# A change to a kernel

A Trainium2 kernel in raw Bass. Each change is traced through the code before it is run; then its result is given, and at the end why.

## The inputs

From the reference program:

~~~python
D_MODEL = 2048
BATCH = 1
SEQ = 512
DEPTH = 2
N_HEADS_MLA = 8
QK_NOPE_DIM = 128
QK_ROPE_DIM = 64
V_HEAD_DIM = 128
Q_LORA_RANK = 512
KV_LORA_RANK = 256
D_MLA = N_HEADS_MLA * V_HEAD_DIM
ROPE_THETA = 10000.0
Q_BLOCK = 128
POOL_WINDOWS = (2, 4, 8, 16)
N_POOL_GROUPS = 4
POOL_GROUP_DIM = 128
D_POOL = N_POOL_GROUPS * POOL_GROUP_DIM
N_CONV_HEADS = 4
CONV_HEAD_DIM = 128
D_CONV = N_CONV_HEADS * CONV_HEAD_DIM
CONV_WIDTH = 3
D_MIX = D_MLA + D_POOL + D_CONV
SPLIT_SIZES = (Q_LORA_RANK, KV_LORA_RANK, QK_ROPE_DIM, D_MLA, D_POOL, D_POOL, D_CONV, D_CONV, D_CONV, D_CONV)
D_IN_PROJ = sum(SPLIT_SIZES)
LN_EPS = 1e-5
RMS_EPS = 1e-6
DEEPNORM_ALPHA = (2 * DEPTH) ** 0.25
DEEPNORM_BETA = (8 * DEPTH) ** -0.25
DEPTH_2 = 1
D_MIX_2 = D_MODEL
WIDTH_A = D_MIX_2 // 2
WIDTH_B = D_MIX_2 - WIDTH_A
CHUNK = 128
HEADS_A = 8
DH_A = WIDTH_A // HEADS_A
HEADS_B = 16
DH_B = WIDTH_B // HEADS_B
EPS = 1e-6
D_IN = sum(SPLIT_SIZES_2)
_drawn_inputs = setup_inputs
def setup_inputs(seed=0):
    out = dict(first_inputs(seed))
    for name, value in second_inputs(seed + 1).items():
        if name != "x":
            out[name + "_2"] = value
    return out
def setup_inputs(seed=0):
    import zlib
    import numpy as np
    out = dict(_drawn_inputs(seed))
    spreads = {}
    factors = {'emb_ln_g': 4.664,
     'emb_ln_b': 4.542,
     'q_norm_g': 8.0,
     'kv_norm_g': 8.0,
     'pool_scale': 3.975,
     'b_out': 39.936,
     'ln_g': 3.599,
     'ln_b': 3.256,
     'b_ada_2': 15.752,
     'ln_v_b_2': 64.0,
     'norm_g_2': 2.765,
     'ln_v_g_2': 6.971,
     'b_s_2': 6.475}
    for name, (base, spread) in spreads.items():
        noise = np.random.default_rng([zlib.crc32(name.encode()), seed]).standard_normal(out[name].shape)
        drawn = base * np.exp(spread * noise) if base else spread * noise
        out[name] = __import__('jax').numpy.asarray(drawn.astype(out[name].dtype))
    for name, factor in factors.items():
        out[name] = (out[name] * factor).astype(out[name].dtype)
    return out
~~~

## The kernel

This version passes the check below. Parts that the changes do not touch are left out, as marked.

~~~python
import numpy as np
import concourse.bass as bass
from concourse import mybir
from concourse.alu_op_type import AluOpType as ALU
F32, F32R, BF16, I32 = mybir.dt.float32, mybir.dt.float32r, mybir.dt.bfloat16, mybir.dt.int32
ACT = mybir.ActivationFunctionType
AXX = mybir.AxisListType.X
P = 128
NT = 512
D = 2048
KT = D // P
DEPTH = 2
HEADS, NOPE, ROPE, VDIM = 8, 128, 64, 128
Q_LORA, KV_LORA = 512, 256
QB = NT // P
UNIT = 1024
SLOTS = 4
# ... lines 18 to 20 left out
LN_EPS, RMS_EPS = 1e-5, 1e-6
# ... lines 22 to 29 left out
T_Q = 34
T_KR = 38
IN_TILES = 39
EV_TILES = 38
POS_HEAD = 2 * IN_TILES
# ... lines 35 to 38 left out
B2_HEADS = 16
PAIRS = 8
DH2 = 64
A_HEADS = 8
# ... lines 43 to 49 stand in the diff
B2_UNITS = 2 * B2_STEPS
HB = DEPTH * HEADS
ADA_TILES = 3 * KT
ADA_UNITS = 2 * ADA_TILES
ADA_LAYER = ADA_UNITS // DEPTH
C_QG, C_KVG, C_PS, C_CW, C_BO, C_LG, C_LB = 0, 4, 6, 10, 22, 38, 54
LAYER_COLS = 70
E_G, E_B, E_NG, E_FG, E_BADA, E_BF = 0, 16, 32, 48, 64, 112
EXTRA_COLS = 113
SB0 = 16512
KB = 1024
OFF_XH, OFF_XL, OFF_Y, OFF_G = 0, 32 * KB, 64 * KB, 96 * KB
OFF_RAW, OFF_WH, OFF_WL = 128 * KB, 144 * KB, 160 * KB
OFF_A = 176 * KB
OFF_TAB = 195 * KB
OFF_P = 197 * KB
OFF_T = 202 * KB
# ... lines 67 to 70 left out
def build(nc, layers, extra, stream, wada, wsT, wpool, rows, cond, positions, invf, xT, outT):
    from contextlib import ExitStack
    ctx = ExitStack()
    with ctx:
# ... lines 75 to 81 left out
        def sem(name):
            return ctx.enter_context(nc.semaphore(name))
        XH = at("x_hi", [P, KT, NT], F32R, OFF_XH)
        XL = at("x_lo", [P, KT, NT], F32R, OFF_XL)
        Y = at("x_res", [P, KT, NT], F32, OFF_Y)
        G = at("mix", [P, KT, NT], F32, OFF_G)
        RAW = at("w_raw", [P, SLOTS, UNIT], F32, OFF_RAW)
        WH = at("w_hi", [P, SLOTS, UNIT], F32R, OFF_WH)
        WL = at("w_lo", [P, SLOTS, UNIT], F32R, OFF_WL)
# ... lines 91 to 104 left out
        SQ2 = at("squares2", [P, KT, NT], F32, OFF_XH)
        H32 = at("h_unshifted", [P, KT, NT], F32, OFF_XL)
        VA = at("v_a", [P, QB, WIDTH_A], F32, OFF_A)
        BN = at("bn", [P, QB, 2, 6], F32, OFF_P)
        MV = at("mean_var", [P, QB, 2], F32, OFF_P + 256)
# ... lines 110 to 115 left out
        T0 = at("tmp0", [P, NT], F32, OFF_T)
        U = at("conv_u", [P, NT + TAPS - 1], F32, OFF_P)
        Y1 = at("tmp1", [P, NT], F32, OFF_P + 2 * KB + 512)
        SB = at("shift", [P, NT], F32, OFF_A)
        CT = at("centred", [P, NT], F32, OFF_A + 2 * KB)
        SQ = at("squares", [P, NT], F32, OFF_A + 4 * KB)
# ... lines 122 to 127 stand in the diff
                               ("cols", DEPTH * LAYER_COLS, F32), ("ext_cols", EXTRA_COLS, F32),
                               ("mod_parts", ADA_UNITS, F32), ("stats", 32, F32), ("recips", 16, F32),
                               ("mod", ADA_TILES, F32), ("norm_gain", KT, F32), ("pick", 2 * B2_HEADS, F32R),
                               ("neg_pick1", P, F32R)):
            small[name] = at(name, [P, cols], dt, o)
            if name == "cols":
                assert DEPTH * LAYER_COLS >= P
                small["neg_pick0"] = at("neg_pick0", [P, P], F32R, o)
            o += -(-cols * (2 if dt == BF16 else 4) // 32) * 32
        IDN, ONES, MASK, COL, NP0, EXT, MODP, ST, RC, MOD, NG, PICK, NP1 = small.values()
        NPICK = (NP0, NP1)
        IDB = IDN[:, :].bitcast(BF16)[:, 1::2]
# ... lines 140 to 154 stand in the diff
        def col(l, c):
            return COL[:, bass.ds(l * LAYER_COLS + c, 1)]
        slot_uses = [len(range(s, LAYER_UNITS, SLOTS)) for s in range(SLOTS)]
        def unit(l, pos):
            return pos % SLOTS, l * LAYER_UNITS + pos, l * slot_uses[pos % SLOTS] + pos // SLOTS + 1
# ... lines 160 to 164 left out
        def step_units(l, s):
            if l < B2 and s >= LAYER_UNITS // 2:
# ... lines 167 to 172 stand in the diff
            l, pos, cols = step_units(l, s)
            for n in units:
                slot, before, uses = unit(l, pos + n)
                act.wait_ge(raw_in[slot], 16 * uses)
                if not (isinstance(l, int) and l == 0 and pos + n < SLOTS):
                    act.wait_ge(w_used, freed(l, pos + n))
                nc.scalar.activation(WH[:, slot, :cols[n]], RAW[:, slot, :cols[n]], ACT.Copy).then_inc(w_hi, 1)
        def split_lo(dve, l, s, units=(0, 1)):
            if l == B2 and s >= B2_STEPS:
                return
            l, pos, cols = step_units(l, s)
            for n in units:
                slot, before, uses = unit(l, pos + n)
                dve.wait_ge(w_hi, before + 1)
                nc.vector.tensor_tensor(out=WL[:, slot, :cols[n]], in0=RAW[:, slot, :cols[n]],
                                        in1=WH[:, slot, :cols[n]].bitcast(F32), op=ALU.subtract).then_inc(w_lo, 1)
        def products(out, wh, wl, xh, xl, first, last):
            nc.tensor.matmul(out, wh, xl, start=first, stop=False)
            nc.tensor.matmul(out, wl, xh, start=False, stop=False)
            return nc.tensor.matmul(out, wh, xh, start=False, stop=last)
        block = ctx.enter_context(nc.Block())
        @block.sync
        def _(sp):
            def load(l, pos):
                slot, before, uses = unit(l, pos)
                sp.dma_start(RAW[:, slot, :], stream[bass.ds(before, 1), :, :].rearrange("u p n -> p (u n)"))\
                  .then_inc(raw_in[slot], 16)
# ... lines 200 to 206 stand in the diff
            for pos in range(SLOTS):
                load(0, pos)
            def layer(l):
                for pos in range(SLOTS, LAYER_UNITS + SLOTS):
                    ll, pp = (l, pos) if pos < LAYER_UNITS else (l + 1, pos - LAYER_UNITS)
                    sp.wait_ge(w_lo, freed(ll, pp))
                    load(ll, pp)
            for l in range(DEPTH):
                layer(l)
            for pos in range(SLOTS, B2_UNITS):
                sp.wait_ge(w_lo, freed(B2, pos))
                load(B2, pos)
            for m in range(KT):
                sp.wait_ge(S["fin"], m + 1)
                sp.dma_start(outT[m], Y[:, m, :]).then_inc(S["stored"], 16)
            sp.wait_ge(S["stored"], 16 * KT)
        @block.gpsimd
        def _(pool):
# ... lines 225 to 233 stand in the diff
                                    pattern=[[-1, P]], channel_multiplier=1).then_inc(S["pool_set"], 1)
# ... lines 235 to 243 stand in the diff
                for i in range(QB):
                    pool.wait_ge(S["s_rc"], QB * h8 + i + 1)
                    pi = PR[:, poff(i):poff(i + 1)]
                    nc.gpsimd.tensor_scalar(pi, pi, ST[:, 12 + i:13 + i], None, ALU.mult).then_inc(S["p_norm"], 1)
# ... lines 248 to 253 left out
            def layer(l):
                pool.wait_ge(S["x_lo_s"], KT * (l + 1))
                pool.dma_start(WP[:, :, :], wpool[bass.ds(l, 1), :, :, :].rearrange("u p g n -> p (u g) n"))\
                    .then_inc(S["wpool_in"], 16)
                pool.dma_start(CONDB[:, :], cond.broadcast_to([P, D])).then_inc(S["cond_in"], 16)
# ... lines 259 to 280 left out
            for t in range(QB):
                pool.wait_ge(S["bn_set"], 3 * QB + 2 + t + 1)
# ... lines 283 to 295 left out
            for h in range(B2_HEADS):
                softmax_norm(HB + h)
                if h + 2 < B2_HEADS:
                    neg_pick(h + 2)
        @block.scalar
# ... lines 301 to 320 stand in the diff
            nc.scalar.activation(CS[:, :], T0[:, :], ACT.Sin).then_inc(S["cs_done"], 1)
            for s in range(2):
# ... lines 323 to 329 stand in the diff
                def evac(m, dst, func):
                    split(l, m + 2)
                    act.wait_ge(w_used, step_done(l, m))
                    return nc.scalar.activation(dst, PS[m % 2][:, :], func)
                for m in range(8):
                    evac(T_GATE + m, G[:, m, :], ACT.Silu).then_inc(S["in_ev"], 1)
                    if m == 0:
                        act.wait_ge(S["cond_in"], 16 * (l + 1))
                        nc.scalar.activation(CONDB[:, :], CONDB[:, :], ACT.Silu).then_inc(S["cond_silu"], 1)
                for j in range(GROUPS):
                    m = T_POOL + 2 * j
                    evac(m, G[:, 8 + j, :], ACT.Silu).then_inc(S["in_ev"], 1)
                    evac(m + 1, T0[:, :], ACT.Copy).then_inc(S["in_ev"], 1)
                for j in range(GROUPS):
# ... lines 344 to 347 left out
                    evac(m, T0[:, :], ACT.Copy).then_inc(S["in_ev"], 1)
# ... lines 349 to 435 left out
            def softmax_exp(hh, i, scale):
                act.wait_ge(S["s_nb"], QB * hh + i + 1)
                act.wait_ge(S["p_tr"], QB * hh)
                nc.scalar.activation(PR[:, poff(i):poff(i + 1)], PS[5 - i % 2][:, :P * (i + 1)], ACT.Exp,
                                     bias=ST[:, 4 + i:5 + i], scale=scale,
                                     accum_out=ST[:, 8 + i:9 + i]).then_inc(S["s_exp"], 1)
            def to_mix(l, k, n):
# ... lines 443 to 445 left out
                nc.scalar.activation(XH[:, k, :], G[:, k, :], ACT.Copy).then_inc(S["mix_hi"], 1)
            for l in range(DEPTH):
                layer(l)
            def rms_sd(r):
                act.wait_ge(S["r_v"], r + 1)
# ... lines 451 to 480 stand in the diff
            nc.scalar.activation(TV[0:16, :], U[0:16, 0:NT], ACT.Ln).then_inc(S["f_act"], 1)
            def q_hi(p):
                act.wait_ge(w_used, step_done(B2, T2_PAIR + 4 * p))
                act.wait_ge(S["s_mm"], QB * (HB + 2 * p))
                if p == 0:
                    act.wait_ge(S["sg_mm"], A_HEADS)
                nc.scalar.activation(QNH[:, :], PS[1][:, :], ACT.Copy, scale=Q2_SCALE).then_inc(S["qn_hi"], 1)
# ... lines 488 to 537 left out
            def mix2(k):
                if k >= 8:
                    act.wait_ge(S["pv_out"], HB + 2 * (k - 7))
                nc.scalar.activation(XH[:, k, :], G[:, k, :], ACT.Copy).then_inc(S["mix_hi"], 1)
# ... lines 542 to 554 left out
            half_split(T2_OUT + 2, 1)
            for m in range(KT):
# ... lines 557 to 563 stand in the diff
        def _(dve):
            V = nc.vector
            TT, TS, STT = V.tensor_tensor, V.tensor_scalar, V.scalar_tensor_tensor
            def split(l, s, units=(0, 1)):
                split_lo(dve, l, s, units)
                if l < B2 and 3 <= s <= T_KV + 1:
                    for n in range(ADA_LAYER * (s - 3) // (T_KV - 1), ADA_LAYER * (s - 2) // (T_KV - 1)):
                        ada(l, n)
            def ada(l, n):
                g = ADA_LAYER * l + n
                if n == 0:
                    dve.wait_ge(S["cond_silu"], l + 1)
# ... lines 576 to 582 left out
            dve.wait_ge(S["const_in"], 32)
            n = 0
            def rot(ins):
                nonlocal n
                n += 1
                ins.then_inc(S["rng"], 1)
                dve.wait_ge(S["rng"], n)
# ... lines 590 to 597 left out
            for part in (part1, part2, part3):
                rot(STT(out=posf[:, :], in0=turns[:, :], scalar=-part, in1=posf[:, :], op0=ALU.mult, op1=ALU.add))
            rot(TS(posf[:, :], posf[:, :], ST[:, 2:3], PI_BELOW, ALU.add, ALU.min))
            TS(posf[:, :], posf[:, :], -PI_BELOW, None, ALU.max).then_inc(S["ang"], 1)
            for s in range(2):
                split(0, s)
            def stat(n, k):
# ... lines 605 to 672 stand in the diff
                TT(out=src[96:128, :], in0=src[0:32, :], in1=CS[64:96, :], op=ALU.mult).then_inc(cnt, 1)
                dve.wait_ge(cnt, base + 3)
                return TR[0:ROPE, :], src[64:128, :]
            def layer(l):
                iev = lambda m: EV_TILES * l + m + 1
                def pool_group(j):
                    w = 2 << j
                    step = 32 * l + (0, 5, 12, 21)[j]
                    src = T0
                    for d in range(j + 1):
                        dst, sh = (Y1, U)[d % 2], 1 << d
                        V.tensor_copy(dst[:, 0:sh], src[:, 0:sh]).then_inc(S["pool_step"], 1)
# ... lines 685 to 690 left out
                    STT(out=z[:, w - 1:NT], in0=src[:, w - 1:NT], scalar=1.0 / w, in1=T0[:, w - 1:NT],
                        op0=ALU.mult, op1=ALU.subtract).then_inc(S["pool_step"], 1)
# ... lines 693 to 838 left out
                for m in range(KT):
                    split(l, IN_TILES + HEADS + m + 2)
                    dve.wait_ge(w_used, step_done(l, IN_TILES + HEADS + m))
                    if m == 0:
                        dve.wait_ge(S["res"], KT * (l + 1))
                    TT(out=Y[:, m, :], in0=Y[:, m, :], in1=PS[m % 2][:, :], op=ALU.add).then_inc(S["out_ev"], 1)
                    if m == 1:
                        dve.wait_ge(S["zero"], 2 * (l + 1))
                        stat(l + 1, 0)
# ... lines 848 to 854 stand in the diff
                   in1=PTH[i % 2][:, :P * (i + 1)].bitcast(F32), op=ALU.subtract).then_inc(S["pt_lo"], 1)
# ... lines 856 to 858 left out
            def recip(hh, i):
                dve.wait_ge(S["s_exp"], QB * hh + i + 1)
                V.reciprocal(ST[:, 12 + i:13 + i], ST[:, 8 + i:9 + i]).then_inc(S["s_rc"], 1)
            def row_max(hh, i, scale):
# ... lines 863 to 865 left out
                V.reduce_max(ST[:, i:i + 1], PS[5 - i % 2][:, :P * (i + 1)], axis=AXX).then_inc(S["s_max"], 1)
                dve.wait_ge(S["s_max"], QB * hh + i + 1)
                TS(ST[:, 4 + i:5 + i], ST[:, i:i + 1], -scale, None, ALU.mult).then_inc(S["s_nb"], 1)
            def to_mix(l, n):
                k = MIX_ORDER[n]
                dve.wait_ge(S["mix_hi"], KT * l + n + 1)
                TT(out=XL[:, k, :], in0=G[:, k, :], in1=XH[:, k, :].bitcast(F32), op=ALU.subtract)\
                    .then_inc(S["mix_lo"], 1)
# ... lines 874 to 885 stand in the diff
            h_lo(KT - 1)
            def va_out(j):
# ... lines 888 to 920 stand in the diff
            dve.wait_ge(S["f_step"], 2)
            TT(out=fe, in0=fe, in1=fx, op=ALU.min).then_inc(S["f_step"], 1)
            dve.wait_ge(S["f_act"], 1)
            TS(fw, fe, 1.0, None, ALU.add).then_inc(S["f_step"], 1)
            TS(fx, fx, 0.0, None, ALU.min).then_inc(S["f_step"], 1)
            dve.wait_ge(S["f_step"], 4)
            STT(out=fe, in0=fw, scalar=-1.0, in1=fe, op0=ALU.add, op1=ALU.subtract).then_inc(S["f_step"], 1)
            dve.wait_ge(S["f_act"], 2)
            dve.wait_ge(S["f_step"], 6)
            V.reciprocal(fw, fw).then_inc(S["f_step"], 1)
            TT(out=fx, in0=fx, in1=fl, op=ALU.subtract).then_inc(S["f_step"], 1)
# ... lines 932 to 934 left out
            TT(out=fx, in0=fx, in1=fe, op=ALU.add).then_inc(S["f_step"], 1)
# ... lines 936 to 938 left out
            TS(F2[:, :], CS[:, :], 0.0, None, ALU.mult).then_inc(S["f2_set"], 1)
# ... lines 940 to 1043 left out
            for m in range(KT):
                if m:
                    split(B2, T2_OUT + m + 2)
# ... lines 1047 to 1054 stand in the diff
        @block.tensor
        def _(pe):
            mm = nc.tensor.matmul
# ... lines 1058 to 1078 stand in the diff
                    slot, before, _ = unit(l, 2 * s + half)
                    if n % 8 == 0:
                        pe.wait_ge(w_lo, before + 1)
                    if ready:
                        pe.wait_ge(ready[0], ready[1] + n + 1)
                    last = products(PS[bank][:rows, :], WH[:, slot, col0:col0 + rows], WL[:, slot, col0:col0 + rows],
                                    XH[:, k, :], XL[:, k, :], n == 0, n == KT - 1)
                    if n % 8 == 7:
                        last.then_inc(w_used, 1)
# ... lines 1088 to 1099 stand in the diff
                    if j == 0:
                        pe.wait_ge(S["wpool_in"], 16 * (l + 1))
                    mm(PS[4][:, :], WP[:, j, :], ((U, Y1)[j % 2])[:, 0:NT], start=True, stop=True)\
                        .then_inc(S["pool_mm"], 1)
                def lat_sums(q):
                    n = 2 * l + q
                    pe.wait_ge(S["sq_sum"], 4 * l + (1, 4)[q])
                    for t in range(QB):
                        last = mm(PS[5][:, t:t + 1], T0[:, t * P:(t + 1) * P], ONES[:, 0:1], start=True, stop=True)
                    last.then_inc(S["lat_mm"], 1)
                def lat_bcast(q):
                    n = 2 * l + q
                    pe.wait_ge(S["lat_dg"], QB * (n + 1))
                    for t in range(QB):
# ... lines 1114 to 1122 stand in the diff
                        lat_bcast(0)
                lat_bcast(1)
                def head_proj(h):
                    hh = HEADS * l + h
                    slot, before, _ = unit(l, POS_HEAD + 2 * h)
                    pe.wait_ge(w_lo, before + 1)
# ... lines 1129 to 1144 left out
                    slot, before, _ = unit(l, POS_HEAD + 2 * h + 1)
# ... lines 1146 to 1212 left out
            def pv(hh, i, out, vcols, v_ready):
# ... lines 1214 to 1217 left out
                for j in range(i + 1):
                    c = slice(j * P, (j + 1) * P)
                    last = products(out[:, i * P:(i + 1) * P], VSH[:, j, vcols], VSL[:, j, vcols],
                                    PTH[i % 2][:, c], PTL[i % 2][:, c], j == 0, j == i)
                last.then_inc(S["pv_mm"], 1)
            def attend(hh):
                trans(hh, 0)
                for i in range(QB):
                    if i < QB - 1:
                        trans(hh, i + 1)
# ... lines 1228 to 1239 stand in the diff
            def va_trans(j):
                pe.wait_ge(S["in2_ev"], T2_VA + j + 1)
                pe.wait_ge(S["va_ev"], max(j - 1, 0))
                buf = (T0, Y1)[j % 2]
                for t in range(QB):
                    last = nc.tensor.transpose(PS[2 + j % 2][:, t * P:(t + 1) * P], buf[:, t * P:(t + 1) * P],
                                               IDN[:, :])
                last.then_inc(S["va_tr"], 1)
            def spatial(h):
                pe.wait_ge(S["sg_v"], QB)
                pe.wait_ge(S["ws_set"], 1)
# ... lines 1251 to 1255 left out
            def scores2(hh, i):
# ... lines 1257 to 1270 left out
                mm(out, F2[r, q], pick, start=False, stop=False)
                mm(PS[bank][:, n - P:n], IDB, MASK[:, :], start=False, stop=True).then_inc(S["s_mm"], 1)
# ... lines 1273 to 1275 left out
            def v_transpose2(p):
                pe.wait_ge(S["v_out"], HB + p + 1)
                pe.wait_ge(S["v_lo"], HB + p)
# ... lines 1279 to 1292 stand in the diff
                return {0: [do(scores2, hh, 3)], 2: [do(trans, hh, 0)], 4: [do(trans, hh, 1)],
                        6: [do(pv2, hh, 0), do(trans, hh, 2)], 8: [do(pv2, hh, 1), do(trans, hh, 3)],
                        10: [do(pv2, hh, 2)], 12: [do(pv2, hh, 3)]}
            for p in range(PAIRS):
                s, a = T2_PAIR + 4 * p, HB + 2 * p
                pe.wait_ge(S["in2_ev"], T2_F + p)
                pe.wait_ge(S["v_out"], HB + p)
                tile(B2, s, 1, mid=second_half(a - 1) if p else {})
# ... lines 1301 to 1309 left out
            for m in range(KT):
                if m == 0:
                    pe.wait_ge(S["v_out"], HB + PAIRS)
                elif m == 1:
                    pe.wait_ge(S["in2_ev"], T2_F + PAIRS)
                else:
# ... lines 1316 to 1322 stand in the diff
    c = IN_COLS
    out = [c["g_mla"] + P * m for m in range(8)]
# ... lines 1325 to 1350 left out
            units += tile_units(w_out[l], P * m, order=MIX_ORDER)
    return units
# ... lines 1353 to 1359 stand in the diff
    for p in range(PAIRS):
        for part in ("q", "k", "v_b", "g_b"):
            units += tile_units(w_in, c[part] + P * p)
# ... lines 1363 to 1368 left out
def kernel(**inputs):
# ... lines 1370 to 1383 left out
    half = ROPE // 2
# ... lines 1385 to 1408 left out
~~~

## The check

Each version is built for the chip and then run in the instruction-level simulator with its race detector on. The run must end, and the outputs must be finite and agree with the reference within bounds. A version can fail by a data race, a semaphore race, a deadlock, NaN or inf, wrong values, a read of memory that it has not written, or a refusal by the build. The simulator fills memory that was never written with NaN and refuses most reads of bytes that still belong to an earlier tile.

## Change 1, to the kernel above

~~~diff
--- before.py
+++ after.py
@@ -43,7 +43,7 @@
 WIDTH_A = 1024
 B2 = DEPTH
 Q2_SCALE = DH2 ** -0.5
-T2_U, T2_GA, T2_VA, T2_F = 0, 8, 16, 24
+T2_VA, T2_U, T2_GA, T2_F = 0, 8, 16, 24
 T2_PAIR = 25
 T2_OUT = T2_PAIR + 4 * PAIRS
 B2_STEPS = T2_OUT + KT
@@ -122,6 +122,7 @@
         A1 = at("sum1", [P, NT], F32, OFF_A + 6 * KB)
         A2 = at("sum2", [P, NT], F32, OFF_A + 8 * KB)
         DG = [at("diag0", [P, QB, P], F32, OFF_A + 10 * KB), at("diag1", [P, QB, P], F32, OFF_A + 12 * KB)]
+        NBUF = (CT, SQ, A1, A2)
         small = {}
         o = OFF_SM
         for name, cols, dt in (("ident", P, F32), ("ones", P, F32), ("mask", P, BF16),
@@ -140,15 +141,16 @@
         PS = [ctx.enter_context(nc.psum_tensor(f"bank{i}", [P, NT], F32)) for i in range(8)]
         raw_in = [sem(f"raw_in{s}") for s in range(SLOTS)]
         w_hi, w_lo, w_used = sem("w_hi_s"), sem("w_lo_s"), sem("w_used")
-        names = ("const_in xt_in cols_in wpool_in cond_in ada_in0 ada_in1 pool_set ang rng dve_set cs_done "
+        xt_in = [sem(f"xt_in{g}") for g in range(KT // 2)]
+        names = ("const_in cols_in wpool_in cond_in ada_in0 ada_in1 pool_set ang rng dve_set cs_done "
                  "in_ev conv_ready pool_step pool_mm pool_ev conv_step conv_ev ada_done "
                  "sq_done sq_sum lat_mm lat_v lat_sd lat_ri lat_dg lat_bc lat_n lat_hi lat_lo "
                  "proj kn_hi kn_lo v_out v_tr v_hi v_lo qn_hi qn_lo rope_k rope_q qr_hi krh krl "
                  "s_mm s_max s_nb s_exp s_rc p_norm p_tr pt_hi pt_lo pv_mm pv_out "
                  "mix_hi mix_lo out_ev res "
                  "sh_mm sh_b zero ct c_sq sum1 sum2 st_mm st_v st_sd st_ri dg_m dg_r bc_m bc_r sh_tot "
-                 "n_sub n_mul n_x x_hi_s x_lo_s stored "
-                 "cond_silu mod_set r_sq r_sum r_mm r_v r_sd r_ri r_dg r_bc h_mul rows_in ws_set "
+                 "n_sub n_mul n_x x_lo_s stored "
+                 "emb_mm emb_v emb_sd h_hi cond_silu mod_set r_sq r_sum r_mm r_v r_sd r_ri r_dg r_bc h_mul rows_in ws_set "
                  "in2_ev ga_ev va_tr va_ev bn_set sg_sd sg_mul sg_v sg_mm sg_tmp sg_out "
                  "f_step f_act f2_hi f2_set npick out2_ev fin").split()
         S = {n: sem(n) for n in names}
@@ -167,6 +169,8 @@
                 l, s = l + 1, s - LAYER_UNITS // 2
             cols = HEAD_COLS if l < B2 and IN_TILES <= s < IN_TILES + HEADS else (UNIT, UNIT)
             return l, 2 * s, cols
+        def norm_uses(n, k):
+            return 2 * KT * n + 2 * k + 2 if n < DEPTH else 2 * KT * n + k + 1
         def split_hi(act, l, s, units=(0, 1)):
             if l == B2 and s >= B2_STEPS:
                 return
@@ -200,7 +204,7 @@
             sp.dma_start(CS[:, :].bitcast(I32), positions.broadcast_to([P, NT])).then_inc(S["const_in"], 16)
             sp.dma_start(ST[:, 0:3], invf).then_inc(S["const_in"], 16)
             for k in range(KT):
-                sp.dma_start(Y[:, k, :], xT[k]).then_inc(S["xt_in"], 16)
+                sp.dma_start(Y[:, k, :], xT[k]).then_inc(xt_in[k // 2], 16)
                 if k == 0:
                     sp.dma_start(EXT[:, :], extra).then_inc(S["cols_in"], 16)
                     sp.dma_start(COL[:, :], layers).then_inc(S["cols_in"], 16)
@@ -225,9 +229,7 @@
             nc.gpsimd.memset(IDN[:, :], 0.0).then_inc(S["pool_set"], 1)
             nc.gpsimd.memset(MASK[:, :], 0.0).then_inc(S["pool_set"], 1)
             nc.gpsimd.memset(ONES[:, :], 1.0).then_inc(S["pool_set"], 1)
-            nc.gpsimd.memset(A1[:, :], 0.0).then_inc(S["pool_set"], 1)
-            nc.gpsimd.memset(A2[:, :], 0.0).then_inc(S["pool_set"], 1)
-            pool.wait_ge(S["pool_set"], 5)
+            pool.wait_ge(S["pool_set"], 3)
             nc.gpsimd.affine_select(out=IDN[:, :], in_=IDN[:, :], compare_op=ALU.not_equal, fill=1.0, base=0,
                                     pattern=[[-1, P]], channel_multiplier=1).then_inc(S["pool_set"], 1)
             nc.gpsimd.affine_select(out=MASK[:, :], in_=MASK[:, :], compare_op=ALU.is_ge, fill=MASKED, base=0,
@@ -235,9 +237,9 @@
             def normalise_sub(n):
                 pool.wait_ge(S["sh_tot"], n + 1)
                 for k in range(KT):
-                    buf = (CT, SQ)[k % 2]
-                    if k >= 2:
-                        pool.wait_ge(S["n_x"], KT * n + k - 1)
+                    buf = NBUF[k % 4]
+                    if k >= 4:
+                        pool.wait_ge(S["n_x"], norm_uses(n, k - 4))
                     nc.gpsimd.tensor_tensor(out=buf[:, :], in0=Y[:, k, :], in1=SB[:, :], op=ALU.subtract)\
                         .then_inc(S["n_sub"], 1)
             def softmax_norm(h8):
@@ -301,20 +303,31 @@
         def _(act):
             def stat_square(n, k):
                 act.wait_ge(S["ct"], KT * n + k + 1)
-                act.wait_ge(S["sum2"], KT * n + k)
+                act.wait_ge(S["sum2"], KT * (n - 1) + k)
                 nc.scalar.activation(SQ[:, :], CT[:, :], ACT.Square).then_inc(S["c_sq"], 1)
             def stat_shift(n):
                 act.wait_ge(S["sh_mm"], n + 1)
                 nc.scalar.activation(SB[:, :], PS[2][:, :], ACT.Copy, scale=1.0 / P).then_inc(S["sh_b"], 1)
             def norm_end(n):
-                act.wait_ge(S["st_v"], 4 * n + 4)
-                nc.scalar.activation(ST[:, 24:28], ST[:, 20:24], ACT.Sqrt).then_inc(S["st_sd"], 1)
+                if n:
+                    act.wait_ge(S["st_v"], 4 * n)
+                    nc.scalar.activation(ST[:, 24:28], ST[:, 20:24], ACT.Sqrt).then_inc(S["st_sd"], 1)
                 for k in range(KT):
-                    act.wait_ge(S["n_x"], KT * n + k + 1)
+                    buf = NBUF[k % 4]
+                    gain, offset = norm_cols(n, k)
+                    act.wait_ge(S["n_mul"], KT * n + k + 1)
+                    nc.scalar.activation(Y[:, k, :], buf[:, :], ACT.Identity, bias=offset, scale=gain)\
+                        .then_inc(S["n_x"], 1)
                     if n == DEPTH:
+                        act.wait_ge(S["n_x"], norm_uses(n, k))
                         nc.scalar.activation(SQ2[:, k, :], Y[:, k, :], ACT.Square).then_inc(S["r_sq"], 1)
-                        continue
-                    nc.scalar.activation(XH[:, k, :], Y[:, k, :], ACT.Copy).then_inc(S["x_hi_s"], 1)
+                    else:
+                        nc.scalar.activation(XH[:, k, :], buf[:, :], ACT.Identity, bias=offset, scale=gain)\
+                            .then_inc(S["n_x"], 1)
+            def norm_cols(n, k):
+                if n == 0:
+                    return EXT[:, E_G + k:E_G + k + 1], EXT[:, E_B + k:E_B + k + 1]
+                return col(n - 1, C_LG + k), col(n - 1, C_LB + k)
             def split(l, s, units=(0, 1)):
                 split_hi(act, l, s, units)
             act.wait_ge(S["ang"], 1)
@@ -323,7 +336,10 @@
                 split(0, s)
             stat_shift(0)
             for k in range(KT):
-                stat_square(0, k)
+                act.wait_ge(S["ct"], k + 1)
+                nc.scalar.activation(SQ2[:, k, :], Y[:, k, :], ACT.Square).then_inc(S["c_sq"], 1)
+            act.wait_ge(S["emb_v"], 4)
+            nc.scalar.activation(A2[:, :], A2[:, :], ACT.Sqrt).then_inc(S["emb_sd"], 1)
             norm_end(0)
             def layer(l):
                 ev = lambda m: EV_TILES * l + m
@@ -451,30 +467,30 @@
                 nc.scalar.activation(ST[:, 24:28], ST[:, 20:24], ACT.Sqrt).then_inc(S["r_sd"], 1)
             def half_split(s, n):
                 split_hi(act, B2, s, (n,))
-            rms_sd(0)
+            act.wait_ge(S["r_v"], 1)
+            nc.scalar.activation(A2[:, :], A2[:, :], ACT.Sqrt).then_inc(S["r_sd"], 1)
             for k in range(KT):
                 act.wait_ge(S["h_mul"], k + 1)
                 nc.scalar.activation(XH[:, k, :], H32[:, k, :], ACT.Identity, bias=MOD[:, k:k + 1])\
-                    .then_inc(S["x_hi_s"], 1)
+                    .then_inc(S["h_hi"], 1)
             for s in range(T2_F):
                 j = s % 8
                 split(B2, s + 2)
                 act.wait_ge(w_used, step_done(B2, s))
-                if s < T2_GA:
+                if s < T2_U:
+                    if j >= 2:
+                        act.wait_ge(S["va_tr"], j - 1)
+                    nc.scalar.activation((T0, Y1)[j % 2][:, :], PS[s % 2][:, :], ACT.Gelu).then_inc(S["in2_ev"], 1)
+                elif s < T2_GA:
                     nc.scalar.activation(G[:, j, :], PS[s % 2][:, :], ACT.Gelu).then_inc(S["in2_ev"], 1)
-                elif s < T2_VA:
+                else:
                     if j >= 2:
                         act.wait_ge(S["ga_ev"], j - 1)
                     nc.scalar.activation((T0, Y1)[j % 2][:, :], PS[s % 2][:, :], ACT.Silu).then_inc(S["in2_ev"], 1)
-                else:
-                    if j < 2:
-                        act.wait_ge(S["ga_ev"], 7 + j)
-                    else:
-                        act.wait_ge(S["va_tr"], j - 1)
-                    nc.scalar.activation((T0, Y1)[j % 2][:, :], PS[s % 2][:, :], ACT.Gelu).then_inc(S["in2_ev"], 1)
+                if s == T2_U:
+                    act.wait_ge(S["bn_set"], 3 * QB + 1)
+                    nc.scalar.activation(ST[:, 24:28], ST[:, 20:24], ACT.Sqrt).then_inc(S["sg_sd"], 1)
             split(B2, T2_F + 2)
-            act.wait_ge(S["bn_set"], 3 * QB + 1)
-            nc.scalar.activation(ST[:, 24:28], ST[:, 20:24], ACT.Sqrt).then_inc(S["sg_sd"], 1)
             act.wait_ge(S["f_step"], 3)
             nc.scalar.activation(Y1[0:16, :], Y1[0:16, :], ACT.Exp).then_inc(S["f_act"], 1)
             act.wait_ge(S["f_step"], 4)
@@ -557,7 +573,7 @@
                 if m:
                     split(B2, T2_OUT + m + 2)
                 act.wait_ge(S["out2_ev"], m + 1)
-                act.wait_ge(S["r_sum"], KT + m)
+                act.wait_ge(S["r_sum"], m)
                 nc.scalar.activation(SQ[:, :], Y[:, m, :], ACT.Square).then_inc(S["r_sq"], 1)
             rms_sd(1)
         @block.vector
@@ -605,68 +621,83 @@
                 if k == 0:
                     dve.wait_ge(S["sh_b"], n + 1)
                 dve.wait_ge(S["c_sq"], KT * n + k)
-                dve.wait_ge(S["sum1"], KT * n + k)
+                dve.wait_ge(S["sum1"], KT * (n - 1) + k)
                 TT(out=CT[:, :], in0=Y[:, k, :], in1=SB[:, :], op=ALU.subtract).then_inc(S["ct"], 1)
                 dve.wait_ge(S["ct"], KT * n + k + 1)
                 TT(out=A1[:, :], in0=A1[:, :], in1=CT[:, :], op=ALU.add).then_inc(S["sum1"], 1)
                 dve.wait_ge(S["c_sq"], KT * n + k + 1)
-                dve.wait_ge(S["sum2"], KT * n + k)
+                dve.wait_ge(S["sum2"], KT * (n - 1) + k)
                 TT(out=A2[:, :], in0=A2[:, :], in1=SQ[:, :], op=ALU.add).then_inc(S["sum2"], 1)
-            def rms_sum(r, k, sq):
-                dve.wait_ge(S["r_sq"], KT * r + k + 1)
+            def rms_sum(k):
+                dve.wait_ge(S["r_sq"], KT + k + 1)
                 if k == 0:
-                    V.tensor_copy(A1[:, :], sq).then_inc(S["r_sum"], 1)
+                    V.tensor_copy(A1[:, :], SQ[:, :]).then_inc(S["r_sum"], 1)
                 else:
-                    dve.wait_ge(S["r_sum"], KT * r + k)
-                    TT(out=A1[:, :], in0=A1[:, :], in1=sq, op=ALU.add).then_inc(S["r_sum"], 1)
-            def rms_end(r):
-                dve.wait_ge(S["r_mm"], r + 1)
+                    dve.wait_ge(S["r_sum"], k)
+                    TT(out=A1[:, :], in0=A1[:, :], in1=SQ[:, :], op=ALU.add).then_inc(S["r_sum"], 1)
+            def rms_end():
+                dve.wait_ge(S["r_mm"], 2)
                 TS(ST[:, 20:24], PS[3][:, 0:4], 1.0 / D, RMS_EPS, ALU.mult, ALU.add).then_inc(S["r_v"], 1)
-                dve.wait_ge(S["r_sd"], r + 1)
+                dve.wait_ge(S["r_sd"], 2)
                 V.reciprocal(ST[:, 28:32], ST[:, 24:28]).then_inc(S["r_ri"], 1)
-                dve.wait_ge(S["r_ri"], r + 1)
+                dve.wait_ge(S["r_ri"], 2)
                 for t in range(QB):
                     TS(DG[1][:, t, :], IDN[:, :], ST[:, 28 + t:29 + t], None, ALU.mult).then_inc(S["r_dg"], 1)
-                dve.wait_ge(S["r_bc"], r + 1)
-            def norm_end(n, gcol, bcol):
-                dve.wait_ge(S["st_mm"], n + 1)
+                dve.wait_ge(S["r_bc"], 1)
+            def emb_end():
+                dve.wait_ge(S["emb_mm"], 1)
+                TS(SB[:, :], PS[3][:, :], 1.0 / D, None, ALU.mult).then_inc(S["emb_v"], 1)
+                dve.wait_ge(S["emb_v"], 1)
+                TT(out=A1[:, :], in0=SB[:, :], in1=SB[:, :], op=ALU.mult).then_inc(S["emb_v"], 1)
+                dve.wait_ge(S["emb_v"], 2)
+                STT(out=A2[:, :], in0=PS[7][:, :], scalar=1.0 / D, in1=A1[:, :], op0=ALU.mult, op1=ALU.subtract)\
+                    .then_inc(S["emb_v"], 1)
+                dve.wait_ge(S["emb_v"], 3)
+                TS(A2[:, :], A2[:, :], LN_EPS, None, ALU.add).then_inc(S["emb_v"], 1)
+                dve.wait_ge(S["emb_sd"], 1)
+                V.reciprocal(PS[7][:, :], A2[:, :]).then_inc(S["sh_tot"], 1)
+                dve.wait_ge(S["sh_tot"], 1)
+            def norm_end(n):
+                dve.wait_ge(S["st_mm"], n)
                 TS(ST[:, 16:24], PS[3][:, 0:8], 1.0 / D, None, ALU.mult).then_inc(S["st_v"], 1)
-                dve.wait_ge(S["st_v"], 4 * n + 1)
+                dve.wait_ge(S["st_v"], 4 * n - 3)
+                TT(out=ST[:, 28:32], in0=ST[:, 16:20], in1=ST[:, 16:20], op=ALU.mult).then_inc(S["st_v"], 1)
+                dve.wait_ge(S["st_v"], 4 * n - 2)
+                TT(out=ST[:, 20:24], in0=ST[:, 20:24], in1=ST[:, 28:32], op=ALU.subtract).then_inc(S["st_v"], 1)
+                dve.wait_ge(S["st_v"], 4 * n - 1)
+                TS(ST[:, 20:24], ST[:, 20:24], LN_EPS, None, ALU.add).then_inc(S["st_v"], 1)
                 for t in range(QB):
                     TS(DG[0][:, t, :], IDN[:, :], ST[:, 16 + t:17 + t], None, ALU.mult).then_inc(S["dg_m"], 1)
-                TT(out=ST[:, 28:32], in0=ST[:, 16:20], in1=ST[:, 16:20], op=ALU.mult).then_inc(S["st_v"], 1)
-                dve.wait_ge(S["st_v"], 4 * n + 2)
-                TT(out=ST[:, 20:24], in0=ST[:, 20:24], in1=ST[:, 28:32], op=ALU.subtract).then_inc(S["st_v"], 1)
-                dve.wait_ge(S["st_v"], 4 * n + 3)
-                TS(ST[:, 20:24], ST[:, 20:24], LN_EPS, None, ALU.add).then_inc(S["st_v"], 1)
-                dve.wait_ge(S["st_sd"], n + 1)
+                dve.wait_ge(S["st_sd"], n)
                 V.reciprocal(ST[:, 28:32], ST[:, 24:28]).then_inc(S["st_ri"], 1)
-                dve.wait_ge(S["st_ri"], n + 1)
+                dve.wait_ge(S["st_ri"], n)
                 for t in range(QB):
                     TS(DG[1][:, t, :], IDN[:, :], ST[:, 28 + t:29 + t], None, ALU.mult).then_inc(S["dg_r"], 1)
-                dve.wait_ge(S["bc_m"], n + 1)
+                dve.wait_ge(S["bc_m"], n)
                 TT(out=SB[:, :], in0=SB[:, :], in1=PS[2][:, :], op=ALU.add).then_inc(S["sh_tot"], 1)
-                dve.wait_ge(S["bc_r"], n + 1)
+                dve.wait_ge(S["bc_r"], n)
+            def normalise(n):
                 def lo(k):
-                    dve.wait_ge(S["x_hi_s"], KT * n + k + 1)
+                    dve.wait_ge(S["n_x"], norm_uses(n, k))
                     TT(out=XL[:, k, :], in0=Y[:, k, :], in1=XH[:, k, :].bitcast(F32), op=ALU.subtract)\
                         .then_inc(S["x_lo_s"], 1)
-                behind = lo if n < DEPTH else lambda k: rms_sum(0, k, SQ2[:, k, :])
                 for k in range(KT):
-                    buf = (CT, SQ)[k % 2]
+                    buf = NBUF[k % 4]
                     dve.wait_ge(S["n_sub"], KT * n + k + 1)
                     TT(out=buf[:, :], in0=buf[:, :], in1=PS[7][:, :], op=ALU.mult).then_inc(S["n_mul"], 1)
-                    if k:
-                        behind(k - 1)
-                    dve.wait_ge(S["n_mul"], KT * n + k + 1)
-                    TS(Y[:, k, :], buf[:, :], gcol(k), bcol(k), ALU.mult, ALU.add).then_inc(S["n_x"], 1)
-                behind(KT - 1)
-            dve.wait_ge(S["xt_in"], 16 * KT)
-            dve.wait_ge(S["pool_set"], 7)
+                    if k >= 2 and n < DEPTH:
+                        lo(k - 2)
+                if n < DEPTH:
+                    lo(KT - 2)
+                    lo(KT - 1)
+            dve.wait_ge(S["sh_b"], 1)
+            for k in range(KT):
+                dve.wait_ge(xt_in[k // 2], 32)
+                TT(out=Y[:, k, :], in0=Y[:, k, :], in1=SB[:, :], op=ALU.subtract).then_inc(S["ct"], 1)
+            dve.wait_ge(S["pool_set"], 5)
             dve.wait_ge(S["cols_in"], 32)
-            for k in range(KT):
-                stat(0, k)
-            norm_end(0, lambda k: EXT[:, E_G + k:E_G + k + 1], lambda k: EXT[:, E_B + k:E_B + k + 1])
+            emb_end()
+            normalise(0)
             def rope(src, cnt, base):
                 TT(out=TR[0:ROPE, :], in0=src[0:ROPE, :], in1=CS[0:ROPE, :], op=ALU.mult).then_inc(cnt, 1)
                 TT(out=src[64:96, :], in0=src[32:64, :], in1=CS[96:128, :], op=ALU.mult).then_inc(cnt, 1)
@@ -848,7 +879,8 @@
                     if m >= 1:
                         dve.wait_ge(S["out_ev"], KT * l + m + 1)
                         stat(l + 1, m)
-                norm_end(l + 1, lambda k: col(l, C_LG + k), lambda k: col(l, C_LB + k))
+                norm_end(l + 1)
+                normalise(l + 1)
             def pt_lo(hh, i):
                 dve.wait_ge(S["pt_hi"], QB * hh + i + 1)
                 TT(out=PTL[i % 2][:, :P * (i + 1)], in0=PS[6 + i % 2][:, :P * (i + 1)],
@@ -874,12 +906,16 @@
             for l in range(DEPTH):
                 layer(l)
             def h_lo(k):
-                dve.wait_ge(S["x_hi_s"], KT * DEPTH + k + 1)
+                dve.wait_ge(S["h_hi"], k + 1)
                 STT(out=XL[:, k, :], in0=H32[:, k, :], scalar=MOD[:, k:k + 1], in1=XH[:, k, :].bitcast(F32),
                     op0=ALU.add, op1=ALU.subtract).then_inc(S["x_lo_s"], 1)
-            rms_end(0)
+            dve.wait_ge(S["r_mm"], 1)
+            TS(A2[:, :], PS[6][:, :], 1.0 / D, RMS_EPS, ALU.mult, ALU.add).then_inc(S["r_v"], 1)
+            dve.wait_ge(S["r_sd"], 1)
+            V.reciprocal(A2[:, :], A2[:, :]).then_inc(S["r_ri"], 1)
+            dve.wait_ge(S["r_ri"], 1)
             for k in range(KT):
-                STT(out=H32[:, k, :], in0=Y[:, k, :], scalar=NG[:, k:k + 1], in1=PS[7][:, :], op0=ALU.mult,
+                STT(out=H32[:, k, :], in0=Y[:, k, :], scalar=NG[:, k:k + 1], in1=A2[:, :], op0=ALU.mult,
                     op1=ALU.mult).then_inc(S["h_mul"], 1)
                 if k:
                     h_lo(k - 1)
@@ -888,33 +924,40 @@
                 dve.wait_ge(S["va_tr"], j + 1)
                 V.tensor_copy(VA[:, :, j * P:(j + 1) * P], PS[2 + j % 2][:, :].rearrange("p (t d) -> p t d", t=QB))\
                     .then_inc(S["va_ev"], 1)
+            def va_norm():
+                dve.wait_ge(S["va_ev"], A_HEADS)
+                for t in range(QB):
+                    for c in range(2):
+                        V.bn_stats(BN[:, t, c, :], VA[:, t, c * NT:(c + 1) * NT]).then_inc(S["bn_set"], 1)
+                dve.wait_ge(S["bn_set"], 2 * QB)
+                for t in range(QB):
+                    V.bn_aggr(MV[:, t, :], BN[:, t, :, :]).then_inc(S["bn_set"], 1)
+                dve.wait_ge(S["bn_set"], 3 * QB)
+                TS(ST[:, 20:24], MV[:, :, 1], RMS_EPS, None, ALU.add).then_inc(S["bn_set"], 1)
+                split(B2, T2_U + 3)
+                dve.wait_ge(S["sg_sd"], 1)
+                V.reciprocal(ST[:, 28:32], ST[:, 24:28]).then_inc(S["bn_set"], 1)
+                dve.wait_ge(S["bn_set"], 3 * QB + 2)
+                for t in range(QB):
+                    TS(VA[:, t, :], VA[:, t, :], MV[:, t, 0:1], ST[:, 28 + t:29 + t], ALU.subtract, ALU.mult)\
+                        .then_inc(S["bn_set"], 1)
             for s in range(T2_F):
-                split(B2, s + 2)
+                if s != T2_U + 1:
+                    split(B2, s + 2)
                 j = s % 8
-                if T2_GA <= s < T2_VA:
+                if s == 2:
+                    va_out(0)
+                if 2 <= s <= T2_U:
+                    va_out(s - 1)
+                if s == T2_U:
+                    va_norm()
+                if s >= T2_GA:
                     dve.wait_ge(S["in2_ev"], s + 1)
                     TT(out=G[:, j, :], in0=G[:, j, :], in1=(T0, Y1)[j % 2][:, :], op=ALU.mult).then_inc(S["ga_ev"], 1)
-                elif s > T2_VA:
-                    va_out(j - 1)
             split(B2, T2_F + 2)
-            va_out(7)
-            dve.wait_ge(S["va_ev"], A_HEADS)
-            for t in range(QB):
-                for c in range(2):
-                    V.bn_stats(BN[:, t, c, :], VA[:, t, c * NT:(c + 1) * NT]).then_inc(S["bn_set"], 1)
-            dve.wait_ge(S["bn_set"], 2 * QB)
-            for t in range(QB):
-                V.bn_aggr(MV[:, t, :], BN[:, t, :, :]).then_inc(S["bn_set"], 1)
-            dve.wait_ge(S["bn_set"], 3 * QB)
-            TS(ST[:, 20:24], MV[:, :, 1], RMS_EPS, None, ALU.add).then_inc(S["bn_set"], 1)
-            dve.wait_ge(S["sg_sd"], 1)
-            V.reciprocal(ST[:, 28:32], ST[:, 24:28]).then_inc(S["bn_set"], 1)
-            dve.wait_ge(S["bn_set"], 3 * QB + 2)
-            for t in range(QB):
-                TS(VA[:, t, :], VA[:, t, :], MV[:, t, 0:1], ST[:, 28 + t:29 + t], ALU.subtract, ALU.mult)\
-                    .then_inc(S["bn_set"], 1)
             fx, fe, fw, fl = T0[0:16, :], Y1[0:16, :], U[0:16, 0:NT], TV[0:16, :]
             dve.wait_ge(w_used, step_done(B2, T2_F))
+            dve.wait_ge(S["ga_ev"], A_HEADS)
             TS(fx, PS[6][0:16, :], EXT[0:16, E_BF:E_BF + 1], None, ALU.add).then_inc(S["f_step"], 1)
             dve.wait_ge(S["f_step"], 1)
             TS(fe, fx, -1.0, None, ALU.mult).then_inc(S["f_step"], 1)
@@ -1047,8 +1090,8 @@
                 dve.wait_ge(w_used, step_done(B2, T2_OUT + m))
                 STT(out=Y[:, m, :], in0=PS[(T2_OUT + m) % 2][:, :], scalar=MOD[:, 2 * KT + m:2 * KT + m + 1],
                     in1=Y[:, m, :], op0=ALU.mult, op1=ALU.add).then_inc(S["out2_ev"], 1)
-                rms_sum(1, m, SQ[:, :])
-            rms_end(1)
+                rms_sum(m)
+            rms_end()
             for k in range(KT):
                 STT(out=Y[:, k, :], in0=Y[:, k, :], scalar=EXT[:, E_FG + k:E_FG + k + 1], in1=PS[7][:, :],
                     op0=ALU.mult, op1=ALU.mult).then_inc(S["fin"], 1)
@@ -1058,21 +1101,26 @@
             def column_sums(n):
                 mm(PS[2][:, :], ONES[:, :], Y[:, 0, :], start=True, stop=True).then_inc(S["sh_mm"], 1)
             def norm_sums(n):
-                pe.wait_ge(S["sum2"], KT * (n + 1))
+                pe.wait_ge(S["sum2"], KT * n)
                 for a, acc in enumerate((A1, A2)):
                     for t in range(QB):
                         last = mm(PS[3][:, QB * a + t:QB * a + t + 1], acc[:, t * P:(t + 1) * P], ONES[:, 0:1],
                                   start=True, stop=True)
                 last.then_inc(S["st_mm"], 1)
                 for dg, s, bank, out in ((DG[0], S["dg_m"], 2, S["bc_m"]), (DG[1], S["dg_r"], 7, S["bc_r"])):
-                    pe.wait_ge(s, QB * (n + 1))
+                    pe.wait_ge(s, QB * n)
                     for t in range(QB):
                         last = mm(PS[bank][:, t * P:(t + 1) * P], ONES[:, :], dg[:, t, :], start=True, stop=True)
                     last.then_inc(out, 1)
-            pe.wait_ge(S["pool_set"], 7)
-            pe.wait_ge(S["xt_in"], 16 * KT)
+            pe.wait_ge(S["pool_set"], 5)
+            pe.wait_ge(xt_in[0], 32)
             column_sums(0)
-            norm_sums(0)
+            for k in range(KT):
+                pe.wait_ge(S["ct"], k + 1)
+                mm(PS[3][:, :], ONES[:, :], Y[:, k, :], start=k == 0, stop=k == KT - 1)
+                pe.wait_ge(S["c_sq"], k + 1)
+                last = mm(PS[7][:, :], ONES[:, :], SQ2[:, k, :], start=k == 0, stop=k == KT - 1)
+            last.then_inc(S["emb_mm"], 1)
             def tile(l, s, bank, ready=None, order=range(KT), rows=P, mid={}):
                 for n, k in enumerate(order):
                     half, col0 = n // 8, (n % 8) * P
@@ -1088,12 +1136,25 @@
                     for work in mid.get(n, ()):
                         work()
                 return last
+            def first_tiles(l):
+                for k in range(KT):
+                    half, col0 = k // 8, (k % 8) * P
+                    if k % 8 == 0:
+                        pe.wait_ge(w_lo, unit(l, 2 + half)[1] + 1)
+                    pe.wait_ge(S["x_lo_s"], KT * l + k + 1)
+                    for t in range(2):
+                        slot = unit(l, 2 * t + half)[0]
+                        last = products(PS[t][:, :], WH[:, slot, col0:col0 + P], WL[:, slot, col0:col0 + P],
+                                        XH[:, k, :], XL[:, k, :], k == 0, k == KT - 1)
+                        if k == KT - 1:
+                            last.then_inc(w_used, 1 + t)
+                    if k == 7:
+                        last.then_inc(w_used, 1)
             def layer(l):
-                ready = (S["x_lo_s"], KT * l)
-                def in_tile(m, ready=None, mid={}):
-                    if m >= 2 and m < T_KR:
+                def in_tile(m, mid={}):
+                    if m < T_KR:
                         pe.wait_ge(S["in_ev"], EV_TILES * l + m - 1)
-                    tile(l, m, m % 2 if m < T_KR else 7, ready, rows=P if m < T_KR else ROPE, mid=mid)
+                    tile(l, m, m % 2 if m < T_KR else 7, rows=P if m < T_KR else ROPE, mid=mid)
                 def pool_mm(j):
                     pe.wait_ge(S["pool_step"], 32 * l + (5, 12, 21, 32)[j])
                     pe.wait_ge(S["pool_ev"], GROUPS * l + j)
@@ -1114,9 +1175,9 @@
                         last = mm(PS[6][:, t * P:(t + 1) * P], ONES[:, :], T0[:, t * P:(t + 1) * P],
                                   start=True, stop=True)
                     last.then_inc(S["lat_bc"], 1)
-                for m in range(IN_TILES):
-                    in_tile(m, ready if m == 0 else None,
-                            {T_Q: {7: [lambda: lat_sums(0)]}, T_KR: {7: [lambda: lat_sums(1)]}}.get(m, {}))
+                first_tiles(l)
+                for m in range(2, IN_TILES):
+                    in_tile(m, {T_Q: {7: [lambda: lat_sums(0)]}, T_KR: {7: [lambda: lat_sums(1)]}}.get(m, {}))
                     if m in (10, 12, 14, 16):
                         pool_mm((m - 10) // 2)
                     if m == T_Q:
@@ -1228,12 +1289,12 @@
                     pv(hh, i, PS[4], slice(0, VDIM), hh + 1)
             for l in range(DEPTH):
                 layer(l)
-            def rms_sums(r):
-                pe.wait_ge(S["r_sum"], KT * (r + 1))
+            def rms_sums():
+                pe.wait_ge(S["r_sum"], KT)
                 for t in range(QB):
                     last = mm(PS[3][:, t:t + 1], A1[:, t * P:(t + 1) * P], ONES[:, 0:1], start=True, stop=True)
                 last.then_inc(S["r_mm"], 1)
-                pe.wait_ge(S["r_dg"], QB * (r + 1))
+                pe.wait_ge(S["r_dg"], QB)
                 for t in range(QB):
                     last = mm(PS[7][:, t * P:(t + 1) * P], ONES[:, :], DG[1][:, t, :], start=True, stop=True)
                 last.then_inc(S["r_bc"], 1)
@@ -1279,14 +1340,16 @@
                 for t in range(QB):
                     last = nc.tensor.transpose(PS[3][:, t * P:(t + 1) * P], TV[:, t * P:(t + 1) * P], IDN[:, :])
                 last.then_inc(S["v_tr"], 1)
-            rms_sums(0)
-            ready = (S["x_lo_s"], KT * DEPTH)
-            for s in range(T2_F):
-                if s >= 2:
-                    pe.wait_ge(S["in2_ev"], s - 1)
-                tile(B2, s, s % 2, ready if s == 0 else None,
-                     mid={5: [lambda: va_trans(s - 1 - T2_VA)]} if s > T2_VA else {})
-            tile(B2, T2_F, 6, rows=B2_HEADS, mid={5: [lambda: va_trans(7)]})
+            for k in range(KT):
+                pe.wait_ge(S["r_sq"], k + 1)
+                last = mm(PS[6][:, :], ONES[:, :], SQ2[:, k, :], start=k == 0, stop=k == KT - 1)
+            last.then_inc(S["r_mm"], 1)
+            first_tiles(B2)
+            for s in range(2, T2_F):
+                pe.wait_ge(S["in2_ev"], s - 1)
+                tile(B2, s, s % 2, mid={1: [lambda: va_trans(0)] if s == 2 else [],
+                                        5: [lambda: va_trans(s - 1)] if s <= T2_U else []})
+            tile(B2, T2_F, 6, rows=B2_HEADS)
             def do(f, *x):
                 return lambda: f(*x)
             def second_half(hh):
@@ -1316,7 +1379,7 @@
                     pe.wait_ge(S["out2_ev"], m - 1)
                 tile(B2, T2_OUT + m, (T2_OUT + m) % 2, (S["mix_lo"], KT * DEPTH) if m == 0 else None,
                      mid=second_half(HB + B2_HEADS - 1) if m == 0 else {})
-            rms_sums(1)
+            rms_sums()
 IN_COLS = {"q": 0, "kv": 512, "kr": 768, "g_mla": 832, "p_in": 1856, "g_pool": 2368,
            "c_h": 2880, "c_b": 3392, "c_c": 3904, "g_conv": 4416}
 def in_tiles():
@@ -1353,7 +1416,7 @@
 def pack_stream_2(w_in, w_out):
     c = IN_COLS_2
     units = []
-    for part in ("u", "g_a", "v"):
+    for part in ("v", "u", "g_a"):
         for m in range(8):
             units += tile_units(w_in, c[part] + P * m)
     units += tile_units(w_in, c["f"], B2_HEADS)
~~~

### Trace

1. Hunks in order.
- T2 constants: v tiles become steps 0–7, u 8–15, g_a 16–23. The stream packing becomes ("v","u","g_a").
- `NBUF = (CT, SQ, A1, A2)`.
- Semaphores: `xt_in` becomes eight; emb_mm, emb_v, emb_sd and h_hi are added; x_hi_s goes.
- `norm_uses` is added.
- The pool memsets of A1/A2 go, so pool_set ends at 5. `normalise_sub` rotates four buffers.
- ACT: `norm_end` writes Y and XH from the buffer. The embedding squares go to SQ2. The B2 step order changes.
- DVE: `stat` thresholds, `emb_end`, `norm_end`/`normalise`, an A2-based first RMS, `va_norm`.
- PE: embedding sums in banks 3 and 7, `first_tiles`, RMS sums in bank 6, and moved `va_trans`.

2. Input loads. Two DMAs raise each `xt_in[g]` by 16, and DVE waits for 32, the full total of the pair. PE waits for `xt_in[0]` at 32 and reads only Y[:,0]. DVE centres Y in place only after `sh_b`, which follows `sh_mm`, so the column sum has already read Y[:,0]. Does any printed wait still expect pool_set 7? Three memsets plus two affine_selects make 5, and the DVE and PE waits both say 5.

3. Embedding statistics. PE waits `ct >= k+1` and `c_sq >= k+1`. Banks 3 and 7 each hold one group, with start at k=0 and stop at k=15. An all-ones stationary operand gives the column sum on all 128 partitions. DVE then makes SB = mean behind `emb_mm`, and A1 = mean², A2 = E[x²] − A1 and A2 + eps behind `emb_v` waits of 1, 2, 3. ACT takes Sqrt at `emb_v` 4. DVE writes the reciprocal to PS[7] in fp32; the Trainium skill's PSUM page allows a 4-byte VectorE write. PE has finished with the bank, by emb_mm. DVE waits `sh_tot` 1 before it reads PS[7].

4. Are A1 and A2 read unwritten now that the memsets are gone? `emb_end` writes both before reading them. In normalise, pool writes each NBUF entry first. `stat(1,0)` sits behind `zero >= 2`, so the zeroing for the sums is separate; its lines are left out. If pool does the zeroing in its layer, could that overtake ACT's reads of A1/A2? Pool's layer starts with `x_lo_s >= KT*(l+1)`, and each `lo(k)` waits `n_x >= norm_uses(n,k)`, so ACT is done.

5. Normalise ring, n=0. k=0..3 use CT, SQ, A1, A2. At k=4 pool waits n_x >= 2, both ACT reads of CT. At k=15 it waits norm_uses(0,11)=24. For n=1, k=4 gives 34, base 32 plus 2. For n=2, ACT increments n_x once per k; k=4 gives 65, base 64 plus 1. All match. DVE `lo(k-2)` lags by two and `lo(14)`, `lo(15)` close the loop. There is no cycle: n_sub(k) needs ACT at k−4, which needs only n_mul(k−4).

6. ACT now reads EXT gain and bias. Who orders this with the DMA? DVE waits `cols_in >= 32` before `emb_end`, and ACT waits `emb_v >= 4`, so the DMA is covered. Y[:,k] is overwritten by ACT only after n_mul, hence after pool's read. SQ2 shares OFF_XH; XH writes for n=0 follow emb_mm through n_mul.

7. Layer norm counts for n=1,2. st_v waits 1,2,3 then ACT at 4; next 5,6,7 and 8. st_mm, bc_m and bc_r count n; sh_tot counts n+1 because `emb_end` supplied one. sum1/sum2 begin at KT*(n−1)=0. ct and c_sq keep KT from the embedding, so base KT*n holds. A1/A2 are overwritten by pool only after sh_tot, behind st_mm.

8. `first_tiles`. At k=0 w_lo must cover unit 2, at k=8 unit 3; slots 0..3 are all split by then. w_used: +1 at k=7 (slots 0 and 2 halves read), +1 at k=15 t=0 (slot 1), +2 at t=1. Count 1 frees slot 0, count 2 frees slot 1 and finishes tile 0, count 4 frees slots 2 and 3. A wait for 3 is met only at 4, which is late but safe. The skill states that matmuls complete in program order. Banks 0 and 1 were read by DVE before x_lo_s of the new layer, as the out_ev and stat chain precedes it. The two groups sit in different banks, so `start` in one cannot clear the other's bits. The increment of 2 on a matmul is unusual: the overview lists compute semaphores as stepping by 1. Does that refuse the build? No printed line settles it, so a small risk stays.

9. First B2 RMS. ACT waits n_x >= 64+k+1 before squaring Y, PE sums SQ2 into bank 6, and DVE writes A2 after r_mm 1. A2's last NBUF reader, ACT at k=15, precedes r_sq 16. r_sd and r_ri run 1 then 2. r_dg and r_bc now start at zero, and QB and 1 match. The final r_sq base is KT, and r_sum starts at 0. XH rewrites wait h_mul, after r_mm.

10. The v pipeline. PE s=2: n=1 runs va_trans(0) with in2_ev >= 1, n=5 runs va_trans(1) with in2_ev >= 2. ACT reaches 2 after splitting step 3, which needs only tile 1's slots. PE s=3 runs va_trans(2): va_ev >= 1, given by DVE s=2 after split 4, whose slots tile 2 frees. A middle trip, s=5: va_trans(4) needs in2_ev 5 and va_ev 3, met by DVE s=4. The last, s=8: va_trans(7) needs in2_ev 8 and va_ev 6.

11. Deadlock around `va_norm`? ACT at s=8 waits bn_set 13. DVE reaches it from va_ev 8, 8 bn_stats, 4 bn_aggr and one TS, with no ACT step after split 10. Split 10 on ACT comes before the wait. DVE then takes split 11, which ACT does at s=9 after its Sqrt and after tile 9; tile 9's weights were split at DVE s=7. The loop skips the split at s=9 and resumes with split 12 at s=10. Nothing is split twice.

12. The removed wait `ga_ev >= 7+j`: T0/Y1 are first written in the v steps. Then g_a at s=16,17 overwrites T0/Y1 without its own wait; could va_trans(6) or (7) still be reading? ACT's `bn_set >= 13` at s=8 implies va_ev 8, so va_tr 8. It closes. For s>=18 `ga_ev >= j-1` guards. G[:,j] from u is complete before the multiply, as in2_ev is cumulative. DVE waits ga_ev 8 before the f gate writes T0.

13. VA covers OFF_A, including A2. The readers of A2 in the H32 loop are earlier on DVE; pool and ACT reads there ended before r_mm. Pool's later use of VA is keyed to the same bn_set totals 15..18; its body is left out.

14. Weighing: no printed line gives a race or cycle. The riskiest new access is the g_a write to T0/Y1 after the transposes, closed by `act.wait_ge(S["bn_set"], 3 * QB + 1)`. Next come the rewrites of A1/A2, closed by norm_uses and x_lo_s. Remaining doubt is the increment of 2 and unseen aliases. The forecast is that it passes.

Verdict before the run: it passes the check (chance of passing: 83 in 100).

### Result

The version passed the check.

## Why change 1 passed

A near version failed with a data race:

~~~text
RaceCondition: Single-core race (core 0)
WRITE(tmp0_83) without proper synchronization with prior op READ(tmp0_83) which is DVE instruction #1370, but this WRITE is only synchronized with DVE instructions through #1369.
Prior Instruction I-7433 : DVE TensorTensor wait:S[in2_ev]>=23 out=[dt.float32@mix_52_set+3072:[[8192, 128], [1, 512]]] in=[dt.float32@mix_52_set+3072:[[8192, 128], [1, 512]], dt.float32@tmp0_83_set:[[512, 128], [1, 512]]] op=AluOpType.mult  update:S[ga_ev]++1
[cut]
~~~

From that version to this one:

~~~diff
--- before.py
+++ after.py
@@ -958,4 +958,5 @@
             fx, fe, fw, fl = T0[0:16, :], Y1[0:16, :], U[0:16, 0:NT], TV[0:16, :]
             dve.wait_ge(w_used, step_done(B2, T2_F))
+            dve.wait_ge(S["ga_ev"], A_HEADS)
             TS(fx, PS[6][0:16, :], EXT[0:16, E_BF:E_BF + 1], None, ALU.add).then_inc(S["f_step"], 1)
             dve.wait_ge(S["f_step"], 1)
~~~

The g_a tiles now come last before the forget gate, so the DVE multiplies that read T0 and Y1 precede, with only `split(B2, T2_F + 2)` and the wait on `w_used` between, `TS(fx, PS[6][0:16, :], ...)`, which writes T0[0:16], and the next TS, which writes Y1[0:16]. The line `dve.wait_ge(S["ga_ev"], A_HEADS)` orders both: a count of 8 means that all eight multiplies have finished.

The near version lacks only that line. Its message names a write to `tmp0_83` against a DVE read that waited `in2_ev>=23`: the multiply at s=22, j=6, the seventh. The synchronisation that DVE had was indirect. At j=7 ACT waits `ga_ev >= j - 1`, which is 6, and DVE then waits in2_ev 24. That covers the multiplies only through the sixth. The DVE work just before the seventh multiply is `split(B2, s + 2)` at s=22, the subtractions for step T2_F. PE waits on their `w_lo` in that tile, so DVE's wait on `w_used` for T2_F covers them, which agrees with #1369, and it adds no later ga_ev count. The seventh multiply, #1370, stays open.

The deciding rule comes from the message: DVE's program order alone does not order a later DVE write after an earlier DVE read. The Trainium skill's VectorE page warns about same-engine read-after-write.

In the kernel before the change g_a came before v. ACT's `act.wait_ge(S["ga_ev"], 7 + j)` reached 8 at j=1, and the later v work carried that to DVE before the gate.

The trace in hindsight. The forecast was right. Step 12 decided it with "DVE waits ga_ev 8 before the f gate writes T0"; step 14 ranked the g_a write to T0/Y1 as riskier. Step 10 is false in "va_ev 3, met by DVE s=4": DVE s=2 runs va_out(0) and va_out(1), so va_out(2) at s=3 brings va_ev to 3. The conclusion there stands. Step 13 is false in "pool and ACT reads there ended before r_mm": ACT's Sqrt reads A2 after `r_v`, which follows `r_mm`, and `r_sd` orders it. Its "earlier on DVE" is also no ordering by the rule above; the H32 reads of A2 are ordered before the VA writes by `h_mul`, which ACT waits for before `h_hi` and the B2 tiles that lead to `va_tr`. The pass settles for the build and simulator step 8's doubt about the increment of 2; chip behaviour was not run. Steps 4 and 13 rested partly on left-out lines: the zeroing of A1/A2 and pool's use of VA.

To carry over. When a reordering moves the last readers of a scratch buffer next to a new writer on the same engine, list the removed waits that ordered them and check that a wait or an explicit drain covers the last of the readers, for example a wait on the readers' own semaphore at their full count. A count carried through another engine may stop short of the last readers.
